# Transformer stack with sparse, forgetting and stick-breaking attention and gated feed-forwards

A Trainium2 kernel in raw Bass, and a series of changes to it. Each change is traced through the code, then its result is given.

SP streams weights in numbered chunks into the two slots of `raw`; ACT copies each chunk's high part into `whi`, GpSimd writes the remainder into `wlo`, and the PE sums three matmul passes per tile into PSUM. The DVE drains each tile, for example scaling it by the reciprocal norm or adding it to `hT`, and counts it on `acc_free`, which lets the PE reuse the bank two chunks later. Three attention stages (`dsa`, `fox`, `sb`) run 32 units each, passing scores, probabilities, transposes and values between PE, ACT and DVE through their own semaphores. Values that a later weight chunk multiplies are split into a high part by ACT and a low part by the DVE, counted on semaphores such as `h_split` and `m_split`. No scheduler is involved: the order between engines, and between dependent DVE instructions, comes from written waits.

## The inputs

The reference program's inputs, by name, type and shape:

~~~text
x: float32 [1, 512, 1024]
meta: float32 [16, 1024]
norm1_g: float32 [1, 1024]
w_in: float32 [1, 1024, 6568]
b_gate: float32 [1, 3072]
pool_w: float32 [1, 4, 128, 128]
pool_scale: float32 [1, 512]
w_a: float32 [1, 512, 1024]
kv_norm_g: float32 [1, 128]
w_b: float32 [1, 1024, 1024]
conv_w: float32 [1, 3, 512]
w_c: float32 [1, 512, 1024]
w_o: float32 [1, 1024, 1024]
norm2_g: float32 [1, 1024]
w_gate_up: float32 [1, 1024, 5632]
w_down: float32 [1, 2816, 1024]
final_g: float32 [1024]
p_2: float32 [1, 1, 512, 256]
ffn1_norm_2: float32 [1, 1024]
ffn1_w_gate_2: float32 [1, 1024, 2816]
ffn1_w_up_2: float32 [1, 1024, 2816]
ffn1_w_down_2: float32 [1, 2816, 1024]
mix_norm_2: float32 [1, 1024]
w_in_2: float32 [1, 1024, 5128]
forget_bias_2: float32 [1, 8]
q_norm_2: float32 [1, 64]
k_norm_2: float32 [1, 64]
w_branch_fox_2: float32 [1, 512, 1024]
w_branch_sb_2: float32 [1, 512, 1024]
w_out_2: float32 [1, 1024, 1024]
ffn2_norm_2: float32 [1, 1024]
ffn2_w_gate_2: float32 [1, 1024, 2816]
ffn2_w_up_2: float32 [1, 1024, 2816]
ffn2_w_down_2: float32 [1, 2816, 1024]
ple_norm_2: float32 [1, 1024]
w_ple_gate_2: float32 [1, 1024, 1024]
w_ple_proj_2: float32 [1, 256, 1024]
~~~

## The kernel

This version passes the check below. Parts that the changes do not touch are left out, as marked.

~~~python
from contextlib import ExitStack
import concourse.bass as bass
from concourse import mybir
F32 = mybir.dt.float32
F32R = mybir.dt.float32r
ACT = mybir.ActivationFunctionType
ALU = mybir.AluOpType
P = 128
D = 1024
DK = D // P
T = 512
META = 16
TM = T + META
HALF = TM // 2
QB = T // P
CH = 2048
CW = CH // DK
EPS = 1e-6
HEADS = 8
D_LAT = 128
ATTN_SCALE = D_LAT ** -0.5
D_IDX = 32
INDEX_SCALE = HEADS ** -0.5 * D_IDX ** -0.5
TOP_K = T // 4
D_FF = 2816
FK = D_FF // P
HEAD_DIM = 64
DOWN_K = (8, 8, 6)
NEG = -1.0e30
TAKEN = -3.0e38
O_U, O_Q, O_C, O_QI, O_KI, O_CB, O_CC, O_CU, O_G = 0, 512, 1536, 1664, 1920, 1960, 2472, 2984, 3496
KW = D_IDX + HEADS
S_FQ, S_FK, S_FV, S_FL, S_SQ, S_SK, S_SV, S_GF, S_GS = 0, 512, 1024, 1536, 1544, 2056, 2568, 3080, 4104
C_LAT, C_QI, C_Q, C_U, C_CC, C_CU, C_CB, C_AC, C_B, C_O = 0, 1, 2, 6, 8, 10, 12, 14, 26, 34
C_F = (38, 72, 135)
C_D = (60, 94, 157)
C_FQ, C_FK, C_FV, C_FL, C_SQ, C_SK, C_SV, C_MX, C_O2 = 106, 108, 110, 112, 113, 115, 117, 119, 131
C_PG, C_PP, N_CHUNKS = 169, 173, 174
V_N1, V_N2, V_FIN, V_F1, V_MX, V_F2, V_PL, V_BG, V_PS, V_CW, V_KV, V_QN, V_KN, V_ROWS = (
    0, 8, 16, 24, 32, 40, 48, 56, 80, 84, 96, 97, 98, 99)
def lin(value, per=0, i=None):
    return value if i is None else i * per + value
def one(t, n):
    return t[:, n, :] if isinstance(n, int) else t[:, bass.ds(n, 1), :].rearrange("p o t -> p (o t)")
def col(t, n):
    return t[:, n:n + 1] if isinstance(n, int) else t[:, bass.ds(n, 1)]
def build(nc, I, out):
    with ExitStack() as ctx:
        def sb(name, shape, dt=F32):
            return ctx.enter_context(nc.sbuf_tensor(name, shape, dt))
        def sem(name):
            return ctx.enter_context(nc.semaphore(name))
# ... lines 53 to 81 left out
        arena = sb("arena", [P, arena_cols])
        def at(name, off, shape, dt=F32):
            n = 1
            for s in shape[1:]:
                n *= s
            assert off + n <= arena_cols, name
            return nc.alloc_sbuf_tensor_at(name, shape, dt, offset=start + 4 * off)
# ... lines 89 to 156 left out
        ps = ctx.enter_context(nc.psum_tensor("ps", [P, 8, 512], F32))
# ... lines 158 to 191 left out
        def bank(c, t):
            return 4 * (c % 2) + 2 * t
# ... lines 194 to 202 left out
        def raw_level(c, per, i):
            return lin(32 * (c // 2 + 1), 16 * per, i)
# ... lines 205 to 209 left out
        def _(sp):
            def slot(c, k, w):
                return raw[:, c % 2, 0:k * w].rearrange("p (k n) -> p k n", k=k)
            def load(c, parts, per=0, i=None):
                if c >= 2:
                    sp.wait_ge(w_lo, lin(c - 1, per, i))
                    sp.sem_inc(raw_taken, 1)
                for dst, src in parts:
                    sp.dma_start(dst, src).then_inc(raw_in[c % 2], 16)
            def square(c, w, at_col, per=0, i=None):
                s = slot(c, DK, CW)
                sel = slice(at_col, at_col + CW) if isinstance(at_col, int) else bass.ds(sp.snap(at_col), CW)
                load(c, [(s[:, 0:4], w[:, 0:4, sel]), (s[:, 4:8], w[:, 4:8, sel])], per, i)
            def two(c, wa, wb, at_col, per, i):
                s = slot(c, DK, CW)
                sel = bass.ds(sp.snap(at_col), CW)
                load(c, [(s[:, 0:4], wa[:, :, sel]), (s[:, 4:8], wb[:, :, sel])], per, i)
            def ffn(f, gate, up, down):
                with sp.Fori(0, FK // 2) as i:
                    for j in range(2):
                        c = C_F[f] + j
                        s = slot(c, DK, CW)
                        sel = bass.ds(sp.snap(i * CW + P * j), P)
                        load(c, [(s[:, :, 0:P], gate[:, :, sel]), (s[:, :, P:CW], up[:, :, sel])], 2, i)
                with sp.Fori(0, 2) as i:
                    for j in range(2):
                        sel = bass.ds(sp.snap(i * (2 * CW) + j * CW), CW)
                        for r, kn in enumerate(DOWN_K):
                            c = C_D[f] + 3 * j + r
                            s = slot(c, kn, CW)
                            k0, hk = sum(DOWN_K[:r]), kn // 2
                            load(c, [(s[:, 0:hk], down[:, k0:k0 + hk, sel]),
                                     (s[:, hk:kn], down[:, k0 + hk:k0 + kn, sel])], 6, i)
            s = slot(C_LAT, DK, P + KW)
            load(C_LAT, [(s[:, :, 0:P], w1[:, :, O_C:O_C + P]), (s[:, :, P:P + KW], w1[:, :, O_KI:O_KI + KW])])
            square(C_QI, w1, O_QI)
            for c0, o, n in ((C_Q, O_Q, 4), (C_U, O_U, 2), (C_CC, O_CC, 2), (C_CU, O_CU, 2), (C_CB, O_CB, 2)):
                for j in range(n):
                    square(c0 + j, w1, o + CW * j)
            wa = I["w_a"][0].rearrange(kin, p=P)
            wc = I["w_c"][0].rearrange(kin, p=P)
            with sp.Fori(0, 2) as i:
                for q in range(2):
                    c = C_AC + 3 * q
# ... lines 254 to 291 left out
            for j in range(4):
                square(C_PG + j, wg, CW * j)
                if j == 0:
                    sp.wait_ge(tile_done, 2 * C_PG)
                    sp.dma_start(pt[:], I["p_2"][0, 0].rearrange("(b p) d -> p b d", p=P)).then_inc(p_in, 16)
            wp = I["w_ple_proj_2"][0].rearrange(kin, p=P)
            s = slot(C_PP, 2, D)
            load(C_PP, [(s[:, 0:1], wp[:, 0:1]), (s[:, 1:2], wp[:, 1:2])])
            for n in range(DK):
                sp.wait_ge(o_copied, n + 1)
                sp.dma_start(out[0].rearrange("(b p) d -> p b d", p=P)[:, :, P * n:P * n + P],
                             ot[:, :, P * n:P * n + P]).then_inc(o_out, 16)
            sp.wait_ge(o_out, 16 * DK)
        @block.gpsimd
        def _(pool):
# ... lines 307 to 309 left out
            pool.memset(strict01[:], 1.0).then_inc(consts, 1)
            pool.memset(onesblk[:], 0.0).then_inc(consts, 1)
            pool.wait_ge(consts, 5)
            tri = dict(pattern=[[-1, P]], channel_multiplier=1)
# ... lines 314 to 317 left out
            for z, o in enumerate((0, HEAD_DIM)):
                pool.wait_ge(consts, 9 + z)
                pool.memset(onesblk[o:o + HEAD_DIM, o:o + HEAD_DIM], 1.0).then_inc(consts, 1)
            def low(c, per=0, i=None):
                n = n_cols(c)
                pool.wait_ge(w_hi, lin(c + 1, per, i))
                pool.tensor_tensor(wlo[:, c % 2, 0:n], raw[:, c % 2, 0:n], whi[:, c % 2, 0:n].bitcast(F32),
                                   ALU.subtract).then_inc(w_lo, 1)
            def run(c0, c1, body):
                with pool.Fori(0, (c1 - c0) // body) as i:
                    for j in range(body):
                        low(c0 + j, body, i)
# ... lines 330 to 349 left out
        def _(pe):
            def passes(o, s, w_of, xhi, xlo, first, last):
                pe.matmul(o, w_of(whi), xhi, start=first, stop=False)
                pe.matmul(o, w_of(whi), xlo, start=False, stop=False)
                return pe.matmul(o, w_of(wlo), xhi, start=False, stop=last)
            def x_ready(X, k, t):
                if t == 0:
                    pe.wait_ge(x_split, DK * X + k + 1)
            def chunk(c, hi, lo, per=0, i=None, X=None, full=(False, False), widths=(P, P), between=None):
                s, w = c % 2, sum(widths)
                pe.wait_ge(w_lo, lin(c + 1, per, i))
                for t in range(2):
                    if c >= 2:
                        pe.wait_ge(acc_free, lin(2 * (c - 2) + t + 1, 2 * per, i))
                    b, m, o0 = bank(c, t), widths[t], sum(widths[:t])
                    for k in range(DK):
                        if X is not None:
                            x_ready(X, k, t)
                        w_of = lambda wt: wt[:, s, w * k + o0:w * k + o0 + m]
                        if full[t]:
                            for z in range(2):
                                cs = slice(HALF * z, HALF * z + HALF)
                                mm = passes(ps[0:m, b + z, 0:HALF], s, w_of, hi[:, k, cs], lo[:, k, cs], k == 0, k == DK - 1)
                        else:
                            cs = slice(0, T) if hi.shape[2] == T else slice(META, TM)
                            mm = passes(ps[0:m, b, :], s, w_of, hi[:, k, cs], lo[:, k, cs], k == 0, k == DK - 1)
                    mm.then_inc(tile_done, 1)
                    if t == 0 and between:
                        between()
            def norm_sums(S, c):
                pe.wait_ge(ssum_done, 9 * (S + 1))
                if S == 0:
                    for z in range(2):
                        mm = pe.matmul(ps[:, 6 + z, 0:HALF], ones[:], ssum[:, HALF * z:HALF * z + HALF], start=True, stop=True)
                else:
                    mm = pe.matmul(ps[:, bank(c + 1, 0) + 1, :], ones[:], ssum[:, META:TM], start=True, stop=True)
                mm.then_inc(ss_done, 1)
            def pair(c, hi_a, lo_a, hi_b, lo_b, per, i):
                s = c % 2
                pe.wait_ge(w_lo, lin(c + 1, per, i))
                for t in range(2):
                    pe.wait_ge(acc_free, lin(2 * (c - 2) + t + 1, 2 * per, i))
                    for z, (h, l) in enumerate(((hi_a, lo_a), (hi_b, lo_b))):
                        for k in range(4):
                            o = CW * (4 * z + k) + P * t
                            mm = passes(ps[:, bank(c, t) + z, :], s, lambda wt: wt[:, s, o:o + P],
                                        h[:, k, :], l[:, k, :], k == 0, k == 3)
                    mm.then_inc(tile_done, 1)
            def ffn(f, S, X):
                c = C_F[f]
                chunk(c, xh, xl, X=X, between=lambda: norm_sums(S, c))
                chunk(c + 1, xh, xl)
                with pe.Fori(0, FK // 2 - 1) as i:
                    for j in range(2):
                        chunk(c + 2 + j, xh, xl, 2, i)
                c = C_D[f]
                with pe.Fori(0, 2) as i:
                    for j in range(2):
                        for r, kn in enumerate(DOWN_K):
                            cr, k0 = c + 3 * j + r, sum(DOWN_K[:r])
                            pe.wait_ge(w_lo, lin(cr + 1, 6, i))
                            if j == 0:
                                pe.wait_ge(h_split, FK * f + k0 + kn)
                            for t in range(2):
                                if r == 0:
                                    pe.wait_ge(acc_free, lin(2 * (c - 2 + j) + t + 1, 4 * j + 2 * t + 6, i))
                                for k in range(kn):
                                    o = CW * k + P * t
                                    mm = passes(ps[:, bank(c + j, t), :], cr % 2, lambda wt: wt[:, cr % 2, o:o + P],
                                                fh[:, k0 + k, :], fl[:, k0 + k, :], r == 0 and k == 0, r == 2 and k == kn - 1)
                                mm.then_inc(tile_done, 1)
# ... lines 421 to 435 left out
            chunk(C_LAT, xh, xl, X=0, full=(True, True), widths=(P, KW), between=lambda: norm_sums(0, C_LAT))
            chunk(C_QI, xh, xl, between=lambda: pe.wait_ge(rt_done, 1))
            chunk(C_Q, xh, xl)
            pe.wait_ge(acc_free, 2)
# ... lines 440 to 475 left out
            for g in range(4):
                pe.wait_ge(pooled_done, g + 1)
                pe.matmul(ps[:, 2 * g + 1, :], pwt[:, g, :], pooled[:, g, :], start=True, stop=True).then_inc(mix_done, 1)
            chunk(C_CB + 1, xh, xl)
            pe.wait_ge(a_split, 4)
            with pe.Fori(0, 2) as i:
                for q in range(2):
                    c = C_AC + 3 * q
                    chunk(c, xh, xl, 6, i)
                    chunk(c + 1, xh, xl, 6, i)
                    if q == 0:
                        pe.wait_ge(co_split, 4)
                    pair(c + 2, ah, al, coh, col_, 6, i)
            def attention(A, units, scores, key_tiles, value, bank_left):
                def qk(n):
                    if n >= 2:
                        pe.wait_ge(A["lg_read"], n - 1)
                    scores(n).then_inc(A["lg_ready"], 1)
                qk(0)
                qk(1)
                for n in range(units + 1):
                    if n + 2 < units:
                        qk(n + 2)
                    if n < units:
                        h, q = divmod(n, QB)
                        pe.wait_ge(A["p_ready"], n + 1)
                        if n >= 1:
                            pe.wait_ge(A["pt_copy_a"], n)
                            pe.wait_ge(A["pt_copy_d"], n)
                        key_tiles(n, q).then_inc(A["pt_ready"], 1)
                    if n % QB == 0 and n:
                        h = n // QB - 1
                        pe.wait_ge(A["pt_copy_a"], n)
                        pe.wait_ge(A["pt_copy_d"], n)
                        bank_left(h)
                        value(h).then_inc(A["pv_ready"], 1)
            A = att["dsa"]
            pe.wait_ge(acc_free, 2 * C_B)
            def dsa_scores(n):
                h, q = divmod(n, QB)
                w = META + P * (q + 1)
                b = 2 * (n % 2)
                mm = pe.matmul(ps[:, b, 0:min(w, 512)], qT[:, h, P * q:P * q + P], cT[:, 0:min(w, 512)], start=True, stop=True)
                if w > 512:
                    mm = pe.matmul(ps[:, b + 1, 0:w - 512], qT[:, h, P * q:P * q + P], cT[:, 512:w], start=True, stop=True)
                return mm
            def dsa_turn(n, q):
                src = pr[:, n % 2]
                for j in range(q + 1):
                    pe.transpose(ps[:, 4, P * j:P * j + P], src[:, META + P * j:META + P * j + P], ident[:])
                return pe.transpose(ps[0:META, 5, 0:P], src[:, 0:META], ident[:])
            def dsa_value(h):
                o, p = ps[:, 6 + h % 2, :], pT[h % 2]
                pe.matmul(o, ctok[0:META, QB, :], p[0:META, QB, :], start=True, stop=False)
                for j in range(QB):
                    mm = pe.matmul(o[:, P * j:T], ctok[:, j, :], p[:, j, P * j:T], start=False, stop=j == QB - 1)
                return mm
            def dsa_split(h):
                if h >= 2:
                    pe.wait_ge(A["y_split"], h - 1)
            attention(A, QB * HEADS, dsa_scores, dsa_turn, dsa_value, dsa_split)
            pe.wait_ge(A["y_split"], HEADS)
            with pe.Fori(0, 4) as i:
                chunk(C_B, xh, xl, 2, i)
                chunk(C_B + 1, ath, atl, 2, i)
            pe.wait_ge(m_split, DK)
            with pe.Fori(0, 2) as i:
                for j in range(2):
                    chunk(C_O + j, mh, ml, 2, i)
            ffn(0, 1, 1)
            norm_sums(2, C_F[1])
            ffn(1, 3, 2)
            chunk(C_FQ, xh, xl, X=3, between=lambda: norm_sums(4, C_FQ))
            def head_sums(n):
                pe.wait_ge(hq_done, n + 1)
                if n >= 2:
                    pe.wait_ge(hq_rt, n - 1)
                pe.matmul(ps[:, 5 + 2 * (n % 2), :], onesblk[:], rtq[:, n % 2, :], start=True, stop=True).then_inc(hq_ss, 1)
            chunk(C_FQ + 1, xh, xl)
            pe.wait_ge(rs_done, 5)
            for q in range(QB):
                mm = pe.transpose(ps[:, 1, P * q:P * q + P], rs[:, META + P * q:META + P * q + P], ident[:])
            mm.then_inc(rtok_turned, 1)
            head_sums(0)
            head_sums(1)
            for n, c in ((2, C_FK), (4, C_FK + 1)):
                chunk(c, xh, xl)
# ... lines 563 to 593 left out
            F = att["fox"]
# ... lines 595 to 597 left out
            def row(h):
                return HEAD_DIM * (h % 2)
            def fox_scores(n):
                h, q = divmod(n, QB)
                w, r = P * (q + 1), row(h)
                if q == 0:
                    if h == 0:
                        pe.wait_ge(f_done, 1)
                    else:
                        pe.wait_ge(fb_done, h)
                    pe.matmul(ps[:, 1, :], negsel[:, h, :], fF[:], start=True, stop=True).then_inc(fb_ready, 1)
                b = 2 * (n % 2)
                pe.matmul(ps[:, b, 0:w], qF[r:r + HEAD_DIM, h // 2, P * q:P * q + P], kF[r:r + HEAD_DIM, h // 2, 0:w],
                          start=True, stop=False, skip_group_check=True)
                return pe.matmul(ps[:, b, P * q:w], identr[:], causalr[:], start=False, stop=True, skip_group_check=True)
            def fox_turn(n, q):
                for j in range(q + 1):
                    mm = pe.transpose(ps[:, 4, P * j:P * j + P], fp[:, n % 2, P * j:P * j + P], ident[:])
                return mm
            def values(v, h):
                o, p, r = ps[row(h):row(h) + HEAD_DIM, 6 + (h // 2) % 2, :], fpT[h % 2], row(h)
                for j in range(QB):
                    mm = pe.matmul(o[:, P * j:T], v[:, j, HEAD_DIM * h:HEAD_DIM * h + HEAD_DIM], p[:, j, P * j:T],
                                   start=j == 0, stop=j == QB - 1)
                return mm
            def pair_split(A):
                def wait(h):
                    if h >= 4:
                        pe.wait_ge(A["y_split"], h // 2 - 1)
                return wait
            attention(F, QB * HEADS, fox_scores, fox_turn, lambda h: values(vF, h), pair_split(F))
            B = att["sb"]
            pe.wait_ge(F["y_split"], 4)
            def sb_scores(n):
                h, q = divmod(n, QB)
                w, r = P * (q + 1), row(h)
                return pe.matmul(ps[:, n % 2 * 2, 0:w], qS[r:r + HEAD_DIM, h // 2, P * q:P * q + P],
                                 kS[r:r + HEAD_DIM, h // 2, 0:w], start=True, stop=True)
            attention(B, QB * HEADS, sb_scores, fox_turn, lambda h: values(vS, h), pair_split(B))
            pe.wait_ge(B["y_split"], 4)
            with pe.Fori(0, 2) as i:
                for q in range(2):
                    c = C_MX + 3 * q
                    chunk(c, xh, xl, 6, i)
                    chunk(c + 1, xh, xl, 6, i)
                    pair(c + 2, yfh, yfl, ysh, ysl, 6, i)
            pe.wait_ge(m_split, 2 * DK)
            with pe.Fori(0, 2) as i:
                for j in range(2):
# ... lines 647 to 652 left out
            for j in range(2):
                for q in range(QB):
                    mm = pe.transpose(ps[:, 1 + 2 * j, P * q:P * q + P], pt[:, q, P * j:P * j + P], ident[:])
                mm.then_inc(p_turned, 1)
            chunk(C_PG + 2, xh, xl)
            chunk(C_PG + 3, xh, xl)
            pe.wait_ge(p_split, 2)
            pe.wait_ge(w_lo, C_PP + 1)
            for n in range(DK):
                if n >= 4:
                    pe.wait_ge(acc_free, 2 * C_PP + n - 3)
                for k in range(2):
                    o = D * k + P * n
                    mm = passes(ps[:, 2 * (n % 4) + 1, :], 0, lambda wt: wt[:, C_PP % 2, o:o + P],
                                pTh[:, k, :], pTl[:, k, :], k == 0, k == 1)
                mm.then_inc(tile_done, 1)
            pe.wait_ge(acc_free, 2 * C_PP)
            for n in range(DK):
                pe.wait_ge(o_done, n + 1)
# ... lines 672 to 677 left out
        def _(act):
# ... lines 679 to 689 left out
            def high(c, per=0, i=None):
                n = n_cols(c)
                act.wait_ge(raw_in[c % 2], raw_level(c, per, i))
                if c >= 2:
                    act.wait_ge(tile_done, lin(2 * (c - 1), 2 * per, i))
                act.activation(whi[:, c % 2, 0:n], raw[:, c % 2, 0:n], ACT.Copy).then_inc(w_hi, 1)
            def feed(S, X, n, gain, per=0, i=None, lo=META):
                nn = lin(n, per, i)
                if S or n:
                    act.wait_ge(ssum_done, lin(9 * S + n + (1 if n else 0), per, i))
                act.activation(sq[:, lo:TM], one(hT, nn)[:, lo:TM], ACT.Square).then_inc(sq_done, 1)
                if X is not None:
                    act.activation(one(xh, nn)[:, lo:TM], one(hT, nn)[:, lo:TM], ACT.Copy,
                                   scale=col(vec, lin(gain + n, per, i))).then_inc(xh_done, 1)
# ... lines 704 to 712 left out
            def ffn(f, S, S_next, X_next, gain):
                c = C_F[f]
                def up(c, n, per=0, i=None):
                    act.wait_ge(acc_free, lin(2 * c + 1, 2 * per, i))
                    act.activation(tmp[:, 1, :], tmp[:, 0, :], ACT.Silu).then_inc(silu_done, 1)
                    high(c + 2, per, i)
                    act.wait_ge(h_done, lin(FK * f + n + 1, per, i))
                    act.activation(one(fh, lin(n, per, i)), tmp[:, 3, :], ACT.Copy).then_inc(h_hi, 1)
                root(S)
                with act.Fori(0, FK // 2) as i:
                    for j in range(2):
                        up(c + j, j, 2, i)
                d = C_D[f]
                with act.Fori(0, 2) as i:
                    for j in range(2):
                        high(d + 3 * j + 2, 6, i)
                        high(d + 3 * j + 3, 6, i)
                        act.wait_ge(acc_free, lin(2 * d + 6 * j + 3, 12, i))
                        feed(S_next, X_next, 2 * j, gain, 4, i)
                        high(d + 3 * j + 4, 6, i)
                        act.wait_ge(acc_free, lin(2 * d + 6 * j + 6, 12, i))
                        feed(S_next, X_next, 2 * j + 1, gain, 4, i)
# ... lines 735 to 759 left out
            for g in range(4):
                act.dma_start(kiT[D_IDX * g:D_IDX * g + D_IDX, :], kw[0:D_IDX, :]).then_inc(ki_rep, 16)
            act.activation(sq[:], cl[:], ACT.Square).then_inc(csq_done, 1)
            high(C_QI + 2)
            high(C_Q + 2)
# ... lines 765 to 795 left out
            def gate(c, kind, q, bias, per, i):
                for t in range(2):
                    act.wait_ge(acc_free, lin(2 * c + t + 1, 2 * per, i))
                    g = tmp[:, 2 * kind + t, :]
                    b = {} if bias is None else {"bias": col(vec, lin(bias + 2 * q + t, 4, i))}
                    act.activation(g, g, ACT.Sigmoid, **b).then_inc(sig_done, 1)
# ... lines 802 to 809 left out
            def softmax_units(A, src, dst, turned, before=None, split=None):
                for n in range(QB * HEADS + 1):
                    if n < QB * HEADS:
                        h, q = divmod(n, QB)
                        w = src(n)[1]
                        if before:
                            before(n)
                        act.wait_ge(A["lg_read"], n + 1)
                        if n >= 2:
                            act.wait_ge(A["pt_ready"], n - 1)
                        act.activation(dst[:, n % 2, 0:w], src(n)[0], ACT.Exp, bias=nmx[:, n:n + 1], scale=-1.0,
                                       accum_out=den[:, n:n + 1]).then_inc(A["exp_done"], 1)
                    if n >= 1:
                        copy_turned(A, n - 1, turned)
                    if n >= 2 and (n - 2) % QB == QB - 1 and split:
                        split((n - 2) // QB)
                if split:
                    split(HEADS - 1)
            def copy_turned(A, n, turned):
                h, q = divmod(n, QB)
                act.wait_ge(A["pt_ready"], n + 1)
                if h >= 2:
                    act.wait_ge(A["pv_ready"], h - 1)
                act.activation(turned[h % 2][:, 0:q + 1, P * q:P * q + P],
                               ps[:, 4, 0:P * (q + 1)].rearrange("p (j t) -> p j t", j=q + 1), ACT.Copy).then_inc(A["pt_copy_a"], 1)
            def dsa_split(h):
                act.wait_ge(att["dsa"]["pv_ready"], h + 1)
                act.activation(ath[:, h, :], ps[:, 6 + h % 2, :], ACT.Copy).then_inc(att["dsa"]["hi_done"], 1)
            softmax_units(att["dsa"], lambda n: (lm[:, n % 2, 0:META + P * (n % QB + 1)], META + P * (n % QB + 1)), pr, pT,
                          split=dsa_split)
            def merged(hi, n, t, buf, m0, per, i):
                act.wait_ge(m_done, lin(m0 + n, per, i))
                act.activation(one(hi, lin(n - 1, per, i)), buf, ACT.Copy).then_inc(mh_done, 1)
            with act.Fori(0, 4) as i:
                for t in range(2):
# ... lines 845 to 859 left out
            def head_root(n):
                act.wait_ge(hq_ss, n + 1)
                act.activation(rtq[:, n % 2, :], ps[:, 5 + 2 * (n % 2), :], ACT.Sqrt, bias=eps[:],
                               scale=1.0 / HEAD_DIM).then_inc(hq_rt, 1)
            def head_square(n, c):
                act.wait_ge(acc_free, 2 * c + n % 2 + 1)
                if n >= 2:
                    act.wait_ge(hq_out, n - 1)
                act.activation(rtq[:, n % 2, :], qs[:, n % 2, :], ACT.Square).then_inc(hq_done, 1)
            for n0, c in ((0, C_FQ), (2, C_FQ + 1), (4, C_FK), (6, C_FK + 1)):
                if n0:
# ... lines 871 to 887 left out
            def fox_before(n):
                h, q = divmod(n, QB)
                if q == 0:
                    act.wait_ge(fb_ready, h + 1)
                    if h >= 2:
                        act.wait_ge(att["fox"]["lg_read"], QB * (h - 1))
                    act.activation(fb[:, h % 2, :], ps[:, 1, :], ACT.Copy).then_inc(fb_done, 1)
            def pair_split(A, hi):
                def split(h):
                    if h % 2:
                        act.wait_ge(A["pv_ready"], h + 1)
                        act.activation(hi[:, h // 2, :], ps[:, 6 + (h // 2) % 2, :], ACT.Copy).then_inc(A["hi_done"], 1)
                return split
            softmax_units(att["fox"], lambda n: (flm[:, n % 2, 0:P * (n % QB + 1)], P * (n % QB + 1)), fp, fpT,
                          before=fox_before, split=pair_split(att["fox"], yfh))
            B = att["sb"]
# ... lines 904 to 962 left out
        def _(dve):
            steps = [0]
            def link(ins):
                ins.then_inc(dve_seq, 1)
                steps[0] += 1
                dve.wait_ge(dve_seq, steps[0])
            def stt(o, a, s, b, op0, op1):
                return dve.scalar_tensor_tensor(o, a, s, b, op0, op1)
            def clear(S):
                if S:
                    dve.wait_ge(ss_done, S)
                dve.memset(ssum[:], 0.0).then_inc(ssum_done, 1)
            def feed(S, X, n, gain, per=0, i=None, lo=META):
                nn = lin(n, per, i)
                dve.wait_ge(sq_done, lin(DK * S + n + 1, per, i))
                dve.wait_ge(ssum_done, lin(9 * S + 1 + n, per, i))
                dve.tensor_tensor(ssum[:, lo:TM], ssum[:, lo:TM], sq[:, lo:TM], ALU.add).then_inc(ssum_done, 1)
                if X is not None:
                    dve.wait_ge(xh_done, lin(DK * X + n + 1, per, i))
                    stt(one(xl, nn)[:, lo:TM], one(hT, nn)[:, lo:TM], col(vec, lin(gain + n, per, i)),
                        one(xh, nn)[:, lo:TM].bitcast(F32), ALU.mult, ALU.subtract).then_inc(x_split, 1)
            def root(S):
                lo = 0 if S == 0 else META
                dve.wait_ge(rt_done, S + 1)
                dve.reciprocal(rs[:, lo:TM], rt[:, lo:TM]).then_inc(rs_done, 1)
                dve.wait_ge(rs_done, S + 1)
            rsx = rs[:, META:TM]
            rs2 = rs[:].rearrange("p (z t) -> p z t", z=2)
            def done(c, t, per=0, i=None):
                dve.wait_ge(tile_done, lin(2 * c + t + 1, 2 * per, i))
            def scaled(o, c, t, per=0, i=None):
                done(c, t, per, i)
                dve.tensor_tensor(o, ps[0:o.shape[0], bank(c, t), :], rsx[0:o.shape[0]], ALU.mult).then_inc(acc_free, 1)
            def scaled_full(o, c, t):
                done(c, t)
                m, b = o.shape[0], bank(c, t)
                dve.tensor_tensor(o.rearrange("p (z t) -> p z t", z=2), ps[0:m, b:b + 2, 0:HALF], rs2[0:m],
                                  ALU.mult).then_inc(acc_free, 1)
            def update(n, b, factor, inc, per=0, i=None):
                x = one(hT, lin(n, per, i))[:, META:TM]
                stt(x, ps[:, b, :], factor, x, ALU.mult, ALU.add).then_inc(acc_free, inc)
            def ffn(f, S, factor, S_next, X_next, gain):
                c = C_F[f]
                root(S)
                with dve.Fori(0, FK // 2) as i:
                    for j in range(2):
                        n = FK * f + j
                        scaled(tmp[:, 0, :], c + j, 0, 2, i)
                        scaled(tmp[:, 2, :], c + j, 1, 2, i)
                        dve.wait_ge(silu_done, lin(n + 1, 2, i))
                        dve.wait_ge(acc_free, lin(2 * (c + j) + 2, 4, i))
                        dve.tensor_tensor(tmp[:, 3, :], tmp[:, 1, :], tmp[:, 2, :], ALU.mult).then_inc(h_done, 1)
                        dve.wait_ge(h_hi, lin(n + 1, 2, i))
                        nn = lin(j, 2, i)
                        dve.tensor_tensor(one(fl, nn), tmp[:, 3, :], one(fh, nn).bitcast(F32), ALU.subtract).then_inc(h_split, 1)
                        dve.wait_ge(h_split, lin(n + 1, 2, i))
                d = C_D[f]
                clear(S_next)
                with dve.Fori(0, 2) as i:
                    for j in range(2):
                        for t in range(2):
                            n = 2 * j + t
                            done(d + 3 * j + 2, t, 6, i)
                            update(n, bank(d + j, t), factor, 3, 4, i)
                            dve.wait_ge(acc_free, lin(2 * d + 6 * j + 3 * t + 3, 12, i))
                            feed(S_next, X_next, n, gain, 4, i)
# ... lines 1029 to 1052 left out
            def query(c):
                for t in range(2):
                    done(c, t)
                    stt(qT[:, 2 * (c - C_Q) + t, :], ps[:, bank(c, t), :], ATTN_SCALE, rsx, ALU.mult, ALU.mult).then_inc(acc_free, 1)
# ... lines 1057 to 1061 left out
            for n in range(QB * HEADS):
# ... lines 1063 to 1067 left out
                else:
                    dve.wait_ge(score_acc, n)
                    stt(sc[:, q, 0:w], rl[:, n % 2, 0:w], wi[:, q, h:h + 1], sc[:, q, 0:w], ALU.mult, ALU.add).then_inc(score_acc, 1)
            dve.wait_ge(crt_done, 1)
            link(dve.reciprocal(rc[:], rt[:]))
# ... lines 1073 to 1087 left out
            def some_search(n):
                for _ in range(n):
                    next(steps_of_search, None)
# ... lines 1091 to 1146 left out
            with dve.Fori(0, 2) as i:
                for q in range(2):
# ... lines 1149 to 1152 left out
                    for t in range(2):
                        done(c + 2, t, 6, i)
                        b = bank(c + 2, t)
                        dve.wait_ge(sig_done, lin(4 * q + 2 + t + 1, 8, i))
                        dve.tensor_tensor(tmp[:, t, :], tmp[:, t, :], ps[:, b, :], ALU.mult).then_inc(mul_done, 1)
                        dve.tensor_tensor(tmp[:, 2 + t, :], tmp[:, 2 + t, :], ps[:, b + 1, :], ALU.mult).then_inc(acc_free, 1)
                        dve.wait_ge(mul_done, lin(2 * q + t + 1, 4, i))
                        dve.wait_ge(acc_free, lin(2 * (c + 2) + t + 1, 12, i))
                        dve.tensor_tensor(one(msum, lin(2 * q + t, 4, i)), tmp[:, t, :], tmp[:, 2 + t, :], ALU.add).then_inc(m_done, 1)
                    dve.wait_ge(m_done, lin(2 * q + 2, 4, i))
            def softmax_units(A, logits, mask, dst, probs, width, turned, meta, split):
                def masked(n):
                    w = width(n)
                    dve.wait_ge(A["lg_ready"], n + 1)
                    if n >= 2:
                        dve.wait_ge(A["exp_done"], n - 1)
                    dve.tensor_tensor_reduce(dst[:, n % 2, 0:w], logits(n), mask(n), -1.0, 3.0e38, ALU.add, ALU.min,
                                             nmx[:, n:n + 1]).then_inc(A["lg_read"], 1)
                masked(0)
                for n in range(QB * HEADS):
                    h, q = divmod(n, QB)
                    if n + 1 < QB * HEADS:
                        masked(n + 1)
                    w = width(n)
                    dve.wait_ge(A["exp_done"], n + 1)
                    link(dve.reciprocal(rden[:, n:n + 1], den[:, n:n + 1]))
                    dve.tensor_scalar(probs[:, n % 2, 0:w], probs[:, n % 2, 0:w], rden[:, n:n + 1], None, ALU.mult).then_inc(A["p_ready"], 1)
                    if n >= 1:
                        meta_copy(A, n - 1, turned, meta)
                    if n >= 2 and (n - 2) % QB == QB - 1:
                        split((n - 2) // QB)
                meta_copy(A, QB * HEADS - 1, turned, meta)
                split(HEADS - 1)
# ... lines 1186 to 1194 left out
            def dsa_split(h):
                A = att["dsa"]
                dve.wait_ge(A["hi_done"], h + 1)
                dve.tensor_tensor(atl[:, h, :], ps[:, 6 + h % 2, :], ath[:, h, :].bitcast(F32), ALU.subtract).then_inc(A["y_split"], 1)
            def dsa_logits(n):
                w, b = META + P * (n % QB + 1), 2 * (n % 2)
                return ps[:, b:b + 2, :].rearrange("p b k -> p (b k)")[:, 0:w]
            softmax_units(att["dsa"], dsa_logits, lambda n: sc[:, n % QB, 0:META + P * (n % QB + 1)], lm, pr,
                          lambda n: META + P * (n % QB + 1), pT, True, dsa_split)
            def merged(lo_part, hi_part, buf, n, m0, per, i):
                nn = lin(n, per, i)
                dve.wait_ge(mh_done, lin(m0 + n + 1, per, i))
                dve.tensor_tensor(one(lo_part, nn), buf, one(hi_part, nn).bitcast(F32), ALU.subtract).then_inc(m_split, 1)
            with dve.Fori(0, 4) as i:
                for t in range(2):
                    scaled(tmpb[:, t, :], C_B, t, 2, i)
                for t in range(2):
# ... lines 1212 to 1215 left out
                    dve.wait_ge(acc_free, lin(2 * (C_B + 1) + t + 1, 4, i))
                    dve.tensor_tensor(g, g, one(msum, lin(t, 2, i)), ALU.add).then_inc(m_done, 1)
                    merged(ml, mh, g, t, 0, 2, i)
                dve.wait_ge(m_split, lin(2, 2, i))
            project(C_O, 1, 1, V_N2)
            ffn(0, 1, 1.0, 2, None, None)
# ... lines 1222 to 1231 left out
            def head_scaled(n, c):
                if n >= 2:
                    dve.wait_ge(hq_out, n - 1)
                scaled(qs[:, n % 2, :], c, n % 2)
# ... lines 1236 to 1266 left out
            dve.wait_ge(misc_in, 32)
            dve.tensor_tensor(fz[:], ps[0:HEADS, bank(C_FL, 0), :], rsx[0:HEADS], ALU.mult).then_inc(acc_free, 2)
            dve.wait_ge(acc_free, 2 * C_FL + 2)
            dve.tensor_scalar(fz[:], fz[:], fbias[:, 0:1], None, ALU.add).then_inc(fz_done, 1)
            dve.wait_ge(ft_done, 1)
            dve.wait_ge(fz_done, 1)
            link(stt(fz[:], fz[:], 0.0, ft[:], ALU.min, ALU.subtract))
            dve.wait_ge(consts, 14)
            dve.tensor_tensor_scan(fF[:], fone[:], fz[:], 0.0, ALU.mult, ALU.add).then_inc(f_done, 1)
            for j in range(2):
                for t in range(2):
                    done(C_SQ + j, t)
                    stt(qS[:, 2 * j + t, :], ps[:, bank(C_SQ + j, t), :], HEAD_DIM ** -0.5, rsx, ALU.mult, ALU.mult).then_inc(acc_free, 1)
            for j in range(2):
                for t in range(2):
                    scaled(kS[:, 2 * j + t, :], C_SK + j, t)
            for j in range(2):
                tokens(vS, C_SV + j, j)
            def pair_split(A, hi_part, lo_part):
                def split(h):
                    if h % 2:
                        dve.wait_ge(A["hi_done"], h // 2 + 1)
                        dve.tensor_tensor(lo_part[:, h // 2, :], ps[:, 6 + (h // 2) % 2, :], hi_part[:, h // 2, :].bitcast(F32),
                                          ALU.subtract).then_inc(A["y_split"], 1)
                return split
            def fox_mask(n):
                h, q = divmod(n, QB)
                dve.wait_ge(fb_done, h + 1)
                return fb[:, h % 2, 0:P * (q + 1)]
            softmax_units(att["fox"], lambda n: ps[:, 2 * (n % 2), 0:P * (n % QB + 1)], fox_mask, flm, fp,
                          lambda n: P * (n % QB + 1), fpT, False, pair_split(att["fox"], yfh, yfl))
            B = att["sb"]
            split = pair_split(B, ysh, ysl)
            dve.wait_ge(att["fox"]["y_split"], 4)
            for n in range(QB * HEADS):
                h, q = divmod(n, QB)
                w = P * (q + 1)
                z, L, R = ps[:, n % 2 * 2, 0:w], sL[:, n % 2, 0:w], sR[:, n % 2, 0:w]
                dve.wait_ge(sp_done, n + 1)
                if n >= 2:
                    dve.wait_ge(B["p_ready"], n - 1)
                stt(L, z, 0.0, flm[:, n % 2, 0:w], ALU.max, ALU.add).then_inc(sl_done, 1)
                dve.wait_ge(sl_done, n + 1)
                link(dve.tensor_tensor(L[:, w - P:w], L[:, w - P:w], strict01[:], ALU.mult))
                link(dve.tensor_tensor_scan(R[:, ::-1], L[:, ::-1], L[:, ::-1], 0.0, ALU.add, ALU.bypass))
                link(dve.tensor_tensor(R, z, R, ALU.subtract))
                dve.tensor_tensor(R[:, w - P:w], R[:, w - P:w], strict[:], ALU.add).then_inc(B["lg_read"], 1)
                if n >= 1:
                    meta_copy(B, n - 1, None, False)
                if n >= 2 and (n - 2) % QB == QB - 1:
                    split((n - 2) // QB)
            meta_copy(B, QB * HEADS - 1, None, False)
            split(HEADS - 1)
            with dve.Fori(0, 2) as i:
                for q in range(2):
# ... lines 1322 to 1325 left out
                    for t in range(2):
# ... lines 1327 to 1333 left out
                        dve.wait_ge(acc_free, lin(2 * (c + 2) + t + 1, 12, i))
                        dve.tensor_tensor(tmp[:, t, :], tmp[:, t, :], tmp[:, 2 + t, :], ALU.add).then_inc(m_done, 1)
                        merged(m2l, m2h, tmp[:, t, :], n, DK, 4, i)
                    dve.wait_ge(m_split, lin(DK + 2 * q + 2, 4, i))
            project(C_O2, 5, 4, V_F2)
            ffn(2, 5, 0.5, 6, 5, V_PL)
# ... lines 1340 to 1347 left out
            for n in range(DK):
# ... lines 1349 to 1352 left out
                dve.wait_ge(acc_free, 2 * C_PP + n + 1)
                dve.tensor_tensor(x, x, g, ALU.add).then_inc(o_done, 1)
def kernel(**inputs):
    import numpy as np
# ... lines 1357 to 1360 left out
    for name, value in inputs.items():
        a = np.ascontiguousarray(value)
        arrays[f"in_{name}"] = a
        args[name] = nc.dram_tensor(f"in_{name}", a.shape, mybir.dt.from_np(a.dtype), kind="ExternalInput").ap()
    o = nc.dram_tensor("out_0", (1, T, D), F32, kind="ExternalOutput").ap()
# ... lines 1366 to 1369 left out
~~~

## The check

Each version is built for the chip and then run in the instruction-level simulator with its race detector on. The run must end, and the outputs must be finite and agree with the reference within bounds. A version can fail by a data race (a PSUM bank conflict among them), a semaphore race, a deadlock, NaN or inf, wrong values, a read of memory that it has not written, or a refusal by the build. The simulator fills memory that was never written with NaN and refuses most reads of bytes that still belong to an earlier tile.

## Change 1, to the kernel above

~~~diff
--- before.py
+++ after.py
@@ -371,6 +371,7 @@
                                 cs = slice(HALF * z, HALF * z + HALF)
                                 mm = passes(ps[0:m, b + z, 0:HALF], s, w_of, hi[:, k, cs], lo[:, k, cs], k == 0, k == DK - 1)
                         else:
+                            cs = slice(-T, None) if hi.shape[2] == T else slice(META, TM)
                             cs = slice(0, T) if hi.shape[2] == T else slice(META, TM)
                             mm = passes(ps[0:m, b, :], s, w_of, hi[:, k, cs], lo[:, k, cs], k == 0, k == DK - 1)
                     mm.then_inc(tile_done, 1)
@@ -486,7 +487,7 @@
                     if q == 0:
                         pe.wait_ge(co_split, 4)
                     pair(c + 2, ah, al, coh, col_, 6, i)
-            def attention(A, units, scores, key_tiles, value, bank_left):
+            def attention(A, units, width, scores, key_tiles, last_bank, value, split_of):
                 def qk(n):
                     if n >= 2:
                         pe.wait_ge(A["lg_read"], n - 1)
@@ -507,7 +508,7 @@
                         h = n // QB - 1
                         pe.wait_ge(A["pt_copy_a"], n)
                         pe.wait_ge(A["pt_copy_d"], n)
-                        bank_left(h)
+                        split_of(h)
                         value(h).then_inc(A["pv_ready"], 1)
             A = att["dsa"]
             pe.wait_ge(acc_free, 2 * C_B)
@@ -533,12 +534,14 @@
             def dsa_split(h):
                 if h >= 2:
                     pe.wait_ge(A["y_split"], h - 1)
-            attention(A, QB * HEADS, dsa_scores, dsa_turn, dsa_value, dsa_split)
+            attention(A, QB * HEADS, None, dsa_scores, dsa_turn, None, dsa_value, dsa_split)
             pe.wait_ge(A["y_split"], HEADS)
             with pe.Fori(0, 4) as i:
                 chunk(C_B, xh, xl, 2, i)
                 chunk(C_B + 1, ath, atl, 2, i)
-            pe.wait_ge(m_split, DK)
+            pe.wait_ge(m_split, DK - 2)
+            for k in range(2):
+                pe.wait_ge(m_split, DK - 1 + k)
             with pe.Fori(0, 2) as i:
                 for j in range(2):
                     chunk(C_O + j, mh, ml, 2, i)
@@ -550,7 +553,9 @@
                 pe.wait_ge(hq_done, n + 1)
                 if n >= 2:
                     pe.wait_ge(hq_rt, n - 1)
-                pe.matmul(ps[:, 5 + 2 * (n % 2), :], onesblk[:], rtq[:, n % 2, :], start=True, stop=True).then_inc(hq_ss, 1)
+                pe.matmul(ps[:, 5 + 2 * (n % 2), :], onesblk[:], sq[:, 0:T] if False else hsq(n), start=True, stop=True).then_inc(hq_ss, 1)
+            def hsq(n):
+                return rtq[:, n % 2, :]
             chunk(C_FQ + 1, xh, xl)
             pe.wait_ge(rs_done, 5)
             for q in range(QB):
@@ -625,7 +630,7 @@
                     if h >= 4:
                         pe.wait_ge(A["y_split"], h // 2 - 1)
                 return wait
-            attention(F, QB * HEADS, fox_scores, fox_turn, lambda h: values(vF, h), pair_split(F))
+            attention(F, QB * HEADS, None, fox_scores, fox_turn, None, lambda h: values(vF, h), pair_split(F))
             B = att["sb"]
             pe.wait_ge(F["y_split"], 4)
             def sb_scores(n):
@@ -633,7 +638,7 @@
                 w, r = P * (q + 1), row(h)
                 return pe.matmul(ps[:, n % 2 * 2, 0:w], qS[r:r + HEAD_DIM, h // 2, P * q:P * q + P],
                                  kS[r:r + HEAD_DIM, h // 2, 0:w], start=True, stop=True)
-            attention(B, QB * HEADS, sb_scores, fox_turn, lambda h: values(vS, h), pair_split(B))
+            attention(B, QB * HEADS, None, sb_scores, fox_turn, None, lambda h: values(vS, h), pair_split(B))
             pe.wait_ge(B["y_split"], 4)
             with pe.Fori(0, 2) as i:
                 for q in range(2):
@@ -659,7 +664,9 @@
             pe.wait_ge(p_split, 2)
             pe.wait_ge(w_lo, C_PP + 1)
             for n in range(DK):
-                if n >= 4:
+                if n < 4:
+                    pass
+                else:
                     pe.wait_ge(acc_free, 2 * C_PP + n - 3)
                 for k in range(2):
                     o = D * k + P * n
@@ -1015,7 +1022,6 @@
                         dve.wait_ge(h_hi, lin(n + 1, 2, i))
                         nn = lin(j, 2, i)
                         dve.tensor_tensor(one(fl, nn), tmp[:, 3, :], one(fh, nn).bitcast(F32), ALU.subtract).then_inc(h_split, 1)
-                        dve.wait_ge(h_split, lin(n + 1, 2, i))
                 d = C_D[f]
                 clear(S_next)
                 with dve.Fori(0, 2) as i:
@@ -1273,6 +1279,8 @@
             link(stt(fz[:], fz[:], 0.0, ft[:], ALU.min, ALU.subtract))
             dve.wait_ge(consts, 14)
             dve.tensor_tensor_scan(fF[:], fone[:], fz[:], 0.0, ALU.mult, ALU.add).then_inc(f_done, 1)
+            for t in range(2):
+                pass
             for j in range(2):
                 for t in range(2):
                     done(C_SQ + j, t)
@@ -1297,7 +1305,7 @@
                           lambda n: P * (n % QB + 1), fpT, False, pair_split(att["fox"], yfh, yfl))
             B = att["sb"]
             split = pair_split(B, ysh, ysl)
-            dve.wait_ge(att["fox"]["y_split"], 4)
+            dve.wait_ge(F_y := att["fox"]["y_split"], 4)
             for n in range(QB * HEADS):
                 h, q = divmod(n, QB)
                 w = P * (q + 1)
~~~

The change gives `attention` a new parameter list, splits the PE's `m_split` wait, routes the `head_sums` operand through `hsq`, drops the DVE's `h_split` wait in `ffn`, and rewrites some lines in equivalent form. Two things are to be checked: whether every `attention` call matches the new parameter order, and whether the subtract reading `tmp[:, 3, :]` is ordered before the next multiply that overwrites it.

`attention` now takes eight names: `A, units, width, scores, key_tiles, last_bank, value, split_of`. Each of the three calls passes eight arguments, with `None` third and sixth, the score and turn functions fourth and fifth, then the value and split functions. The body reads neither `width` nor `last_bank`, and calls `split_of(h)` before `value(h)`. Every call matches.

In the DVE's `ffn` the subtract of one unit reads `tmp[:, 3, :]`. Before the next multiply writes it, two `scaled` instructions run and `dve.wait_ge(acc_free, lin(2 * (c + j) + 2, 4, i))` asks for both: chunk c + j + 2i is the last of its two-tile chunks counted. The Trainium skill's page on PSUM calls the VectorE queue strict FIFO, with attached increments firing on completion, so these increments follow the earlier subtract. The other reader, ACT's copy into `fh`, is covered by `h_hi`.

The `m_split` waits end at 7 + 1 = 8 = `DK`. `hsq` is bound before `head_sums(0)` and returns the same `rtq` slice. The second assignment of `cs` replaces the first.

Verdict: it passes the check.

Result: the version passed the check.

## Change 2, on top of change 1

~~~diff
--- before.py
+++ after.py
@@ -222,21 +222,20 @@
                 load(c, [(s[:, 0:4], w[:, 0:4, sel]), (s[:, 4:8], w[:, 4:8, sel])], per, i)
             def two(c, wa, wb, at_col, per, i):
                 s = slot(c, DK, CW)
-                sel = bass.ds(sp.snap(at_col), CW)
-                load(c, [(s[:, 0:4], wa[:, :, sel]), (s[:, 4:8], wb[:, :, sel])], per, i)
+                load(c, [(s[:, 0:4], wa[:, :, bass.ds(at_col, CW)]), (s[:, 4:8], wb[:, :, bass.ds(at_col, CW)])], per, i)
             def ffn(f, gate, up, down):
                 with sp.Fori(0, FK // 2) as i:
                     for j in range(2):
                         c = C_F[f] + j
                         s = slot(c, DK, CW)
-                        sel = bass.ds(sp.snap(i * CW + P * j), P)
+                        sel = bass.ds(i * CW + P * j, P)
                         load(c, [(s[:, :, 0:P], gate[:, :, sel]), (s[:, :, P:CW], up[:, :, sel])], 2, i)
                 with sp.Fori(0, 2) as i:
                     for j in range(2):
-                        sel = bass.ds(sp.snap(i * (2 * CW) + j * CW), CW)
                         for r, kn in enumerate(DOWN_K):
                             c = C_D[f] + 3 * j + r
                             s = slot(c, kn, CW)
+                            sel = bass.ds(i * (2 * CW) + j * CW, CW)
                             k0, hk = sum(DOWN_K[:r]), kn // 2
                             load(c, [(s[:, 0:hk], down[:, k0:k0 + hk, sel]),
                                      (s[:, hk:kn], down[:, k0 + hk:k0 + kn, sel])], 6, i)
@@ -1022,6 +1021,7 @@
                         dve.wait_ge(h_hi, lin(n + 1, 2, i))
                         nn = lin(j, 2, i)
                         dve.tensor_tensor(one(fl, nn), tmp[:, 3, :], one(fh, nn).bitcast(F32), ALU.subtract).then_inc(h_split, 1)
+                        dve.wait_ge(h_split, lin(n + 1, 2, i))
                 d = C_D[f]
                 clear(S_next)
                 with dve.Fori(0, 2) as i:
~~~

The change removes `sp.snap` from the column offsets in `two` and the SP's `ffn`, builds the `down` slice inside the `r` loop, and adds a DVE wait on `h_split`. Two things are to be checked: whether `bass.ds` on an unsnapped loop expression gives each `dma_start` the current pass's columns, and whether the `h_split` threshold equals the count reached at that point in every pass.

In SP's `ffn` the gate and up columns start at `i * CW + P * j` with `CW` = 256, over 11 passes and 2 units; the last slice ends at 2560 + 128 + 128 = 2816 = `D_FF`. The down columns start at `i * (2 * CW) + j * CW` and end at 1024 = `D`. Neither contains `r`, so building the slice inside the `r` loop gives three equal slices. `two` hands one `at_col` to both halves.

An expression over the loop variable is lowered to register arithmetic for the instruction that uses it. The helpers `one` and `col` already pass `lin(...)`, which is `i * per + value`, to `bass.ds` without `snap` inside `Fori` loops. The waits and `sem_inc` in `load` leave `i` alone, so each `dma_start` gets the columns of its own pass.

The DVE's subtract raises `h_split` by 1, and call f makes 22 of them. After unit (i, j) the count is 22f + 2i + j + 1, and `lin(n + 1, 2, i)` with `n = FK * f + j` is the same number. The wait is met by its own subtract in every pass.

Verdict: it passes the check.

Result: the version passed the check.

## Change 3, on top of change 1

~~~diff
--- before.py
+++ after.py
@@ -1022,6 +1022,7 @@
                         dve.wait_ge(h_hi, lin(n + 1, 2, i))
                         nn = lin(j, 2, i)
                         dve.tensor_tensor(one(fl, nn), tmp[:, 3, :], one(fh, nn).bitcast(F32), ALU.subtract).then_inc(h_split, 1)
+                        dve.wait_ge(h_split, lin(n + 1, 2, i))
                 d = C_D[f]
                 clear(S_next)
                 with dve.Fori(0, 2) as i:
~~~

The change adds a DVE wait on `h_split` after the subtract that writes `fl` in `ffn`. Two things are to be checked: whether the threshold `lin(n + 1, 2, i)` equals the increments made by then in every pass and every `ffn` call, and whether each subtract is complete before the next unit's multiply writes `tmp[:, 3, :]`.

In the DVE's `ffn`, `n = FK * f + j` with `FK` = 22, so `lin(n + 1, 2, i)` is 22f + j + 1 + 2i. The only increment here is the subtract's `.then_inc(h_split, 1)`, made for 2 units in each of 11 passes. A finished call adds 22, so call f begins at 22f, and after unit (i, j) the count is 22f + 2i + j + 1. The two numbers agree for f = 0, 1 and 2. The increment belongs to an instruction already issued ahead of the wait, whose own wait is on `h_hi`; ACT raises `h_hi` after `h_done`, which the multiply has raised. The new wait closes no circle.

The subtract reads `tmp[:, 3, :]` and writes `fl`. Its increment fires on completion, and the DVE passes the wait only with that increment counted. The next unit's `scaled` instructions and its multiply into `tmp[:, 3, :]` all stand behind the wait, so the read is complete before the write. The PE's wait on `h_split` for `FK * f + k0 + kn` sees the same counts.

Verdict: it passes the check.

Result: the version passed the check.

## Change 4, on top of change 3

~~~diff
--- before.py
+++ after.py
@@ -1317,7 +1317,7 @@
                 stt(L, z, 0.0, flm[:, n % 2, 0:w], ALU.max, ALU.add).then_inc(sl_done, 1)
                 dve.wait_ge(sl_done, n + 1)
                 link(dve.tensor_tensor(L[:, w - P:w], L[:, w - P:w], strict01[:], ALU.mult))
-                link(dve.tensor_tensor_scan(R[:, ::-1], L[:, ::-1], L[:, ::-1], 0.0, ALU.add, ALU.bypass))
+                link(dve.tensor_tensor_scan(R[:, ::-1], L[:, ::-1], L[:, ::-1], 0.0, ALU.bypass, ALU.add))
                 link(dve.tensor_tensor(R, z, R, ALU.subtract))
                 dve.tensor_tensor(R[:, w - P:w], R[:, w - P:w], strict[:], ALU.add).then_inc(B["lg_read"], 1)
                 if n >= 1:
~~~

The change swaps the two operators of the reversed `tensor_tensor_scan` that fills `R` from `L`, so that `ALU.bypass` comes first and `ALU.add` second. Two things are to be checked: whether the value carried from the previous step enters each element of `R`, and whether each element of `L` is counted exactly once in the sum that is then subtracted from `z`.

The scan takes `L[:, ::-1]` as both data operands and starts from 0.0. Its operators apply as in `scalar_tensor_tensor`, with the carried value in the scalar's place: (first data op0 carried) op1 second data. The scan that fills `fF` with `ALU.mult, ALU.add` reads this way, as `fone` times the carried sum plus `fz`. `ALU.bypass` hands on its left operand: in the version it starts from, (L add carried) bypass L keeps the running sum. With the operators exchanged, op0 is (L bypass carried), which is L alone. The carried value enters no element of `R`.

op1 then adds the second data operand, which is L again, so every element of `R` becomes 2L of its own position. The position is counted twice, and those to its right are not counted at all. At the rightmost position the sum should be L and is 2L; further left all the other terms are missing.

The next line forms z − R, the logits of all 32 units of the `sb` attention. Their probabilities, `ysh` and `ysl`, and then `out` carry wrong values.

Verdict: it gives wrong values.

Result: the version gave wrong values.

~~~text
output 0 (1, 512, 1024): relative error 8.506e-01 (under 2e-2 is asked for); farthest at (0, 464, 159): 8.846080780029297 for -16.72050666809082
~~~

## Change 5, on top of change 3

~~~diff
--- before.py
+++ after.py
@@ -1166,7 +1166,7 @@
                         dve.wait_ge(mul_done, lin(2 * q + t + 1, 4, i))
                         dve.wait_ge(acc_free, lin(2 * (c + 2) + t + 1, 12, i))
                         dve.tensor_tensor(one(msum, lin(2 * q + t, 4, i)), tmp[:, t, :], tmp[:, 2 + t, :], ALU.add).then_inc(m_done, 1)
-                    dve.wait_ge(m_done, lin(2 * q + 2, 4, i))
+            dve.wait_ge(m_done, DK)
             def softmax_units(A, logits, mask, dst, probs, width, turned, meta, split):
                 def masked(n):
                     w = width(n)
~~~

The change removes the DVE's wait on `m_done` at the end of each `q` step and puts one wait for `DK` after the loop. Two things are to be checked: whether the adds that read `tmp` are ordered before the next `q` step's writes to `tmp`, and whether `m_done` reaches exactly `DK` in this loop, so that all of `msum` is written before later reads.

For t = 1 the DVE's add reads `tmp[:, 1, :]` and `tmp[:, 3, :]`, writes `msum` and raises `m_done`. The waits in front of it, on `mul_done` and `acc_free`, name the two multiplies ahead of it, so they cover the add of t = 0 but not this one. The deleted line was the wait naming its increment. In step q = 1 the chunk is c = 14 + 3 = 17, whose tile 1 is drained into `tmp[:, 1, :]`, the buffer ACT's `gate` reads for kind 0, t = 1. That drain waits on `tile_done`.

The PE raised `tile_done` for that tile after waiting for `acc_free` at 2 × 15 + 1 + 1 = 32. The add follows the multiply that brings `acc_free` to 2 × 16 + 2 = 34, so the signal says nothing about the add. The write of `tmp[:, 1, :]` races with the add's read. The Trainium skill's page on VectorE says that the drain after each op is not a data-visibility fence, and no wait left in front of that write names the add.

`m_done` gets 2 × 2 × 2 = 8 = `DK` increments, so `msum` is complete after the loop, but that wait comes too late for `tmp`.

Verdict: it fails with a data race.

Result: the version failed with a data race.

~~~text
RaceCondition: Single-core race (core 0)
WRITE(tmp_51) without proper synchronization with prior op READ(tmp_51) which is DVE instruction #277, but this WRITE is only synchronized with DVE instructions through #276.
Prior Instruction I-10275 : DVE TensorTensor out=[dt.float32@msum_78_set:R[DVE_tmp_10280][[4096, 128], [1, 512]]] in=[dt.float32@tmp_51_set+512:[[2048, 128], [1, 512]], dt.float32@tmp_51_set+1536:[[2048, 128], [1, 512]]] op=AluOpType.add  update:S[m_done]++1
Current Instruction I-10289 : DVE TensorTensor wait:S[tile_done]>=R[DVE_tmp_10286] out=[dt.float32@tmp_51_set+512:[[2048, 128], [1, 512]]] in=[dt.float32@ps_set+3072:[[4096, 128], [1, 512]], dt.float32@rs_set+16:[[528, 128], [1, 512]]] op=AluOpType.mult  update:S[acc_free]++1
~~~
